# A change to a kernel

A Trainium2 kernel in raw Bass. Each change is traced through the code before it is run; then its result is given, and at the end why.

## The inputs

From the reference program:

~~~python
D_MODEL = 1024
BATCH = 1
SEQ = 1024
DEPTH = 1
DEC_BATCH = 8
DEC_SEQ = 1
PAST_LEN = 8192
PAGE_SIZE = 128
D_POOL = D_MODEL // 2
D_MLSTM = D_MODEL - D_POOL
POOL_WINDOWS = (2, 4, 8, 16)
POOL_GROUPS = len(POOL_WINDOWS)
POOL_GC = D_POOL // POOL_GROUPS
POOL_BUF = max(POOL_WINDOWS) - 1
NH = 4
DH = D_MLSTM // NH
MLSTM_CHUNK = 64
D_FF = 4 * D_MODEL
IN_DIM = D_POOL + 4 * D_MLSTM + 2 * NH
ALPHA = (2.0 * DEPTH) ** 0.25
BETA = (8.0 * DEPTH) ** -0.25
LN_EPS = 1e-5
kernel_name = "hymba_pool_mlstm_deepnorm_step"
_drawn_inputs = setup_inputs
def setup_inputs(seed: int = 0) -> dict:
    key = jax.random.key(seed)
    ks = jax.random.split(key, 24)
    nrm = jax.random.normal
    f32 = jnp.float32
    x_prompt = nrm(ks[0], (BATCH, SEQ, D_MODEL), f32)
    x_sample = nrm(ks[1], (DEC_BATCH, DEC_SEQ, D_MODEL), f32)
    state_pool = nrm(ks[2], (DEPTH, DEC_BATCH, POOL_BUF, D_POOL), f32)
    state_C = 0.5 * nrm(ks[3], (DEPTH, DEC_BATCH, NH, DH, DH), f32)
    state_n = 0.5 * nrm(ks[4], (DEPTH, DEC_BATCH, NH, DH), f32)
    state_m = nrm(ks[5], (DEPTH, DEC_BATCH, NH), f32)
    w_in = nrm(ks[6], (DEPTH, D_MODEL, IN_DIM), f32) * D_MODEL ** -0.5
    i_bias = 0.1 * nrm(ks[7], (DEPTH, NH), f32)
    f_bias = jnp.broadcast_to(jnp.linspace(3.0, 6.0, NH, dtype=f32), (DEPTH, NH)) + 0.1 * nrm(ks[8], (DEPTH, NH), f32)
    b_gate = jnp.concatenate([i_bias, f_bias], axis=-1)
    w_pool = nrm(ks[9], (DEPTH, POOL_GROUPS, POOL_GC, POOL_GC), f32) * POOL_GC ** -0.5
    pool_scale = 1.0 + 0.02 * nrm(ks[10], (DEPTH, D_POOL), f32)
    w_out = nrm(ks[11], (DEPTH, D_MODEL, D_MODEL), f32) * (D_MODEL ** -0.5) * BETA
    ln1_g = 1.0 + 0.02 * nrm(ks[12], (DEPTH, D_MODEL), f32)
    ln1_b = 0.02 * nrm(ks[13], (DEPTH, D_MODEL), f32)
    w_ff1 = nrm(ks[14], (DEPTH, D_MODEL, D_FF), f32) * D_MODEL ** -0.5
    b_ff1 = 0.02 * nrm(ks[15], (DEPTH, D_FF), f32)
    w_ff2 = nrm(ks[16], (DEPTH, D_FF, D_MODEL), f32) * (D_FF ** -0.5) * BETA
    b_ff2 = 0.02 * nrm(ks[17], (DEPTH, D_MODEL), f32)
    ln2_g = 1.0 + 0.02 * nrm(ks[18], (DEPTH, D_MODEL), f32)
    ln2_b = 0.02 * nrm(ks[19], (DEPTH, D_MODEL), f32)
    return {"x_prompt": x_prompt, "x_sample": x_sample,
            "state_pool": state_pool, "state_C": state_C, "state_n": state_n, "state_m": state_m,
            "w_in": w_in, "b_gate": b_gate, "w_pool": w_pool, "pool_scale": pool_scale,
            "w_out": w_out, "ln1_g": ln1_g, "ln1_b": ln1_b, "w_ff1": w_ff1, "b_ff1": b_ff1,
            "w_ff2": w_ff2, "b_ff2": b_ff2, "ln2_g": ln2_g, "ln2_b": ln2_b}
def setup_inputs(seed=0):
    import zlib
    import numpy as np
    out = dict(_drawn_inputs(seed))
    spreads = {}
    factors = {'pool_scale': 21.752,
     'ln1_g': 2.777,
     'b_ff1': 4.704,
     'b_ff2': 18.593,
     'ln2_g': 8.333,
     'ln2_b': 8.223,
     'ln1_b': 6.832}
    for name, (base, spread) in spreads.items():
        noise = np.random.default_rng([zlib.crc32(name.encode()), seed]).standard_normal(out[name].shape)
        drawn = base * np.exp(spread * noise) if base else spread * noise
        out[name] = jnp.asarray(drawn.astype(out[name].dtype))
    for name, factor in factors.items():
        out[name] = (out[name] * factor).astype(out[name].dtype)
    return out
~~~

## The kernel

This version passes the check below. Parts that the changes do not touch are left out, as marked.

~~~python
from contextlib import ExitStack
import concourse.bass as bass
from concourse import mybir
F32, F32R = mybir.dt.float32, mybir.dt.float32r
ACT = mybir.ActivationFunctionType
ALU = mybir.AluOpType
AX = mybir.AxisListType
P = 128
SEQ, NS = 1024, 8
D = 1024
KC = D // P
NT = SEQ + NS
NBLK = 3
BLK = NT // NBLK
NH, DH = 4, 128
# ... lines 16 to 27 left out
UW = 256
ALPHA = 2.0 ** 0.25
EPS = 1e-5
# ... lines 31 to 36 stand in the diff
N_OUT = N_PROJ + NBLK * KC
GATE_ROWS = 36
PAIRS = NCH // 2
def build_layer(nc, a):
    ctx = ExitStack()
    with ctx:
        base = (nc.sbuf_base + 63) // 64 * 64
        R = {}
        def at(name, shape, off, dt=F32):
            size = 4
            for s in shape[1:]:
                size *= s
            R[name] = off + size
            return nc.alloc_sbuf_tensor_at(name, shape, dt, offset=base + off)
        XROW = NT * 4
        o_xh, o_xl, o_r1 = 0, KC * XROW, 2 * KC * XROW
        o_r2 = 3 * KC * XROW
        o_raw = 4 * KC * XROW
        o_wh = o_raw + 2 * KC * UW * 4
        o_wl = o_wh + 2 * KC * UW * 4
        o_att = o_wl + 2 * KC * UW * 4
        XH = at("x_hi", [P, KC, NT], o_xh, F32R)
        XL = at("x_lo", [P, KC, NT], o_xl, F32R)
        Y = at("y_acc", [P, KC, NT], o_r1)
        RAW = at("w_raw", [P, 2, KC * UW], o_raw)
        WH = at("w_hi", [P, 2, KC * UW], o_wh, F32R)
        WL = at("w_lo", [P, 2, KC * UW], o_wl, F32R)
        QKV = [at("qkv0", [P, 3, NT], o_r2 + 3 * XROW), at("qkv1", [P, 3, NT], o_r2)]
# ... lines 65 to 67 left out
        TB = at("win_b", [P, 8 + NT], o_r2 + 3 * XROW + 16384)
# ... lines 69 to 71 left out
        SR = [at(f"s_raw{q}", [P, KC, UW], o_raw + SLOT * q) for q in range(2)]
        SRL = [at(f"s_raw_lo{q}", [P, KC, UW], o_raw + SLOT * q, F32R) for q in range(2)]
        SS = [at(f"s_sum{q}", [P, 3, 4 * P], o_raw + SLOT * q + 8192) for q in range(2)]
        SSL = [at(f"s_sum_lo{q}", [P, 3, 4 * P], o_raw + SLOT * q + 8192, F32R) for q in range(2)]
        SH = [at(f"s_hi{q}", [P, 4, 4 * P], o_raw + SLOT * q + 14336, F32R) for q in range(2)]
# ... lines 77 to 79 left out
        XHS = at("x_hi_raw", [P, KC, NT], o_xh)
        XLS = at("x_lo_raw", [P, KC, NT], o_xl)
# ... lines 82 to 89 left out
        row = lambda name, ch: at(name, [P, NT], o_r1 + ch * XROW)
# ... lines 91 to 94 left out
        def put(name, shape, dt=F32):
            t = at(name, shape, cur[0], dt)
            cur[0] = (R[name] + 31) // 32 * 32
            return t
# ... lines 99 to 105 left out
        INV = put("inv_count", [P, 16])
# ... lines 107 to 110 left out
        QI = put("q_inter", [P, 2, P])
        HN = put("h_nat", [P, 2, P])
# ... lines 113 to 119 stand in the diff
        ST = put("sample_tmp", [P, 10, NH, NS])
        o_end = cur[0] - 256
        LNT = at("ln_stats", [P, 3, 20], o_end)
        IDN = put("identity", [P, P])
        CST = put("const_T", [P, 92])
# ... lines 125 to 131 stand in the diff
        RP = at("state_qC", [P, P], R["probs"] - 1024)
        HC = at("h_blk", [P, 2, 4, BLK], o_fa + 4096)
# ... lines 134 to 148 left out
        two = [ctx.enter_context(nc.psum_tensor(f"bank{i}", [P, 2, 512], F32)) for i in range(4)]
        bank = [two[i // 2][:, i % 2, :] for i in range(8)]
        PA, PC, PD = [two[2], two[0]], two[3], two[1]
        B_, S_, T_, D_, N_ = bank[3:8]
        def sem(name):
            return ctx.enter_context(nc.semaphore(name))
        raw_in = [sem("raw_in0"), sem("raw_in1")]
        hi_done, lo_done = sem("hi_done"), sem("lo_done")
        gemm_done, gemm_read = sem("gemm_done"), sem("gemm_read")
        x_in = [sem(f"x_in{t}") for t in range(len(TILES))]
        small_in, bias_in, consts = sem("small_in"), sem("bias_in"), sem("consts")
        xT_ready, x_hi, x_lo = sem("xT_ready"), sem("x_hi_done"), sem("x_lo_done")
        stT_ready, stT_read = sem("stT_ready"), sem("stT_read")
        act_row, dve_row = sem("act_row"), sem("dve_row")
# ... lines 163 to 188 stand in the diff
        relu_even, relu_22, sq_even, sq_22, sq_21, t_out = (
# ... lines 190 to 205 left out
        def wslot(t, s):
            return t[:, (s + 1) % 2, :].rearrange("p (k n) -> p k n", k=KC)
# ... lines 208 to 250 left out
        def at_unit(j, r):
# ... lines 252 to 258 stand in the diff
            return plane.rearrange("p x y -> p (x y)").rearrange("p (b h) -> p h b", h=NH)
        def blk(b):
            return slice(BLK * b, BLK * (b + 1))
# ... lines 262 to 273 left out
        RAW_AT = []
# ... lines 275 to 277 left out
        def outputs_to(u):
            return N_GATE + 6 * u if u < U_OUT else N_PROJ + 2 * (u - U_OUT + 1)
# ... lines 280 to 298 left out
        def gap_pair(u, i):
            gap = 6 * (u - 3) + i
            return (gap % 3, gap // 3) if gap >= 0 else (None, None)
# ... lines 302 to 309 left out
        def _(sp):
# ... lines 311 to 314 left out
            for t in range(3, len(TILES)):
                token_dma(sp, XNAT[0:TILES[t][1], t, :], a["x_prompt"], a["x_sample"], t, True, x_in[t])
            def load_rows(d):
# ... lines 318 to 331 stand in the diff
                    sp.dma_start(slot, w_in_v[:, :, UW * j:UW * (j + 1)]).then_inc(raw_in[u % 2], 16)
                else:
# ... lines 334 to 347 stand in the diff
                sp.dma_start(wslot(RAW, s), w1_v[:, :, UW * i:UW * (i + 1)]).then_inc(raw_in[s % 2], 16)
            def load_unit(j, r):
                sp.dma_start(SR[r][:, :, :], w1_v[:, :, bass.ds(j * (2 * UW) + UW * (NCL + r), UW)]).then_inc(s_in[r], 16)
# ... lines 351 to 457 left out
        def _(pool):
# ... lines 459 to 466 left out
            for name, n in (("ln1_g", 8), ("ln1_b", 8), ("b_ff2", 8), ("pool_scale", 4), ("b_ff1", 32)):
                pool.dma_start(CN[r:r + n, :], a[name][0].rearrange("(n p) -> n p", p=P)).then_inc(small_in, 16)
# ... lines 469 to 475 stand in the diff
                pool.dma_start(SMALL[0:NH, 8:16], a["state_m"][0].rearrange("b h -> h b")).then_inc(bias_in, 16)
# ... lines 477 to 481 left out
# ... lines 482 to 488 stand in the diff
                pool.wait_ge(E_ready, 2 * (p + 1))
# ... lines 490 to 503 left out
            for h in range(NH):
# ... lines 505 to 520 left out
                    keep(h + 1, (2,))
# ... lines 522 to 527 stand in the diff
            pool.dma_start(a["pool_p"][0, 0, :, :], UN[0:NBUF, :]).then_inc(nat_out, 16)
# ... lines 529 to 565 left out
        def _(act):
            A = nc.scalar.activation
            def split_hi(u):
                act.wait_ge(raw_in[u % 2], RAW_AT[u])
                if u >= 2:
                    act.wait_ge(gemm_done, outputs_to(u - 2))
                if u == 0:
                    act.wait_ge(dve_row, ROW_PAD)
                    A(gslot(WH)[:, :, 0:NH], wslot(RAW, 0)[:, :, 0:NH], ACT.Copy)
                    A(gslot(WH)[:, :, 32:32 + NH], wslot(RAW, 0)[:, :, NH:2 * NH], ACT.Copy).then_inc(hi_done, 1)
                else:
                    A(WH[:, (u + 1) % 2, :], RAW[:, (u + 1) % 2, :], ACT.Copy).then_inc(hi_done, 1)
            act.wait_ge(consts, 2)
            A(SMALL[:, 3:4], ONES[:, 0:1], ACT.Copy)
            for s in range(2 * len(TILES)):
                t0, n = TILES[s // 2]
# ... lines 582 to 593 left out
            A(CST[:, :], B_[:, 0:92], ACT.Copy).then_inc(stT_read, 1)
            act.wait_ge(stT_ready, 2)
            A(SPT[:, :, :, :].rearrange("p g b r -> p g (b r)"),
# ... lines 597 to 603 stand in the diff
                if kind == "U":
                    A(Y[:, UCH[u, f], blk(b)], src, ACT.Copy).then_inc(gemm_read, 1)
# ... lines 606 to 626 left out
            A(RC[96:96 + NH, :], TM[0:NH, :], ACT.Exp, scale=-1.0).then_inc(act_row, 1)
            act.wait_ge(dve_row, ROW_W)
# ... lines 629 to 635 stand in the diff
                    A(E[:, i, :], row_slice(p, 0)[:, P * i:P * (i + 1)], ACT.Exp,
                      bias=COLS[:, 2 * j + i, 0, h:h + 1]).then_inc(E_ready, 1)
                act.wait_ge(kvT_ready, p + 1)
                if p:
                    act.wait_ge(num_ready, p)
                A(VA[:, :, 0:DH], T_[:, 256:512].rearrange("p (i n) -> p i n", i=2), ACT.Copy).then_inc(v_ready, 1)
            def divide(p):
                act.wait_ge(r_ready, p + 1)
                if p:
                    act.wait_ge(s_ready, p + 1)
# ... lines 646 to 659 stand in the diff
                    elif part == 2:
                        divide(p)
# ... lines 662 to 664 left out
            def cat_hi_part(b, heads):
                ks = slice(4, 8) if heads else slice(0, 4)
# ... lines 667 to 888 left out
        def _(dve):
            V = nc.vector
            stt = V.scalar_tensor_tensor
            def split_lo(u):
                dve.wait_ge(hi_done, u + 1)
                if u == 0:
                    raw, hi, lo = wslot(RAW, 0), gslot(WH).bitcast(F32), gslot(WL)
                    V.tensor_tensor(lo[:, :, 0:NH], raw[:, :, 0:NH], hi[:, :, 0:NH], ALU.subtract)
                    V.tensor_tensor(lo[:, :, 32:32 + NH], raw[:, :, NH:2 * NH], hi[:, :, 32:32 + NH],
                                    ALU.subtract).then_inc(lo_done, 1)
                else:
                    q = (u + 1) % 2
                    V.tensor_tensor(WL[:, q, :], RAW[:, q, :], WH[:, q, :].bitcast(F32), ALU.subtract).then_inc(lo_done, 1)
# ... lines 902 to 972 left out
            def att1(p):
                h, j, cs = pair(p)
# ... lines 975 to 980 stand in the diff
                V.tensor_tensor(KW[:, :, :], T_[:, 0:256].rearrange("p (i n) -> p i n", i=2),
                                COLS[:, 2 * j:2 * j + 2, 2, h:h + 1].to_broadcast([P, 2, P]), ALU.mult).then_inc(kw_ready, 1)
# ... lines 983 to 988 left out
            def att2(p):
                h, j, _ = pair(p)
# ... lines 991 to 1001 left out
            def att3(p):
                h, j, _ = pair(p)
# ... lines 1004 to 1011 left out
                if p == NPAIR - NH:
                    V.tensor_copy(ST[:, 5:7, :, :].rearrange("p a h b -> p (a h b)"), N_[:, 300:364])
                V.reciprocal(SMALL[:, 36:38], SMALL[:, 34:36]).then_inc(r_ready, 1)
# ... lines 1015 to 1025 stand in the diff
                dve.wait_ge(gemm_read, n_out)
# ... lines 1027 to 1039 stand in the diff
            smp_c = [0]
            def step(ins):
                smp_c[0] += 1
                ins.then_inc(smp, 1)
                dve.wait_ge(smp, smp_c[0])
# ... lines 1045 to 1048 left out
            def q_times_C(x):
# ... lines 1050 to 1056 left out
                if x:
                    step(V.tensor_tensor(PRODQ[:, 0, :], PRODQ[:, 0, :], PRODQ[:, 1, :], ALU.add))
# ... lines 1059 to 1068 stand in the diff
                if u == 6:
                    step(V.tensor_reduce(ROWSEL[:, :, :].rearrange("p b h -> p (b h)"),
# ... lines 1071 to 1074 left out
                if u == 9:
                    dve.wait_ge(smp_kept, 3 * NH)
                    V.tensor_tensor(ST[:, 0, :, :], q_s, k_s, ALU.mult)
# ... lines 1078 to 1089 stand in the diff
            def cat_lo_part(b, heads):
# ... lines 1091 to 1098 stand in the diff
                                ALU.subtract).then_inc(cat_lo, 1)
# ... lines 1100 to 1104 left out
            step(V.tensor_tensor(nq, nq, s_, ALU.add))
            step(V.tensor_tensor(ST[:, 4, :, :], nq, em_s, ALU.max))
# ... lines 1107 to 1113 stand in the diff
            V.tensor_tensor(ST[:, 0, :, :], k_s, dw_s, ALU.mult)
# ... lines 1115 to 1495 left out
        def _(pe):
            def mm(out, lhsT, rhs, start=True, stop=True):
                return nc.tensor.matmul(out, lhsT, rhs, start=start, stop=stop, skip_group_check=True)
# ... lines 1499 to 1533 left out
            pe.wait_ge(lo_done, 1)
            gates(0)
# ... lines 1536 to 1542 stand in the diff
                last = tr(S_[:, P * g:P * g + NS * NBUF], SPN[0:NS * NBUF, P * g:P * (g + 1)])
            last.then_inc(stT_ready, 1)
            def unit_product(u, f, b, n, ks=range(KC), before=None):
                pe.wait_ge(gemm_read, n - 2)
                cs = slice(P * f, P * (f + 1))
                return split_product(bank[n % 3][:, 0:BLK], lambda k: wslot(WH, u)[:, k, cs], lambda k: wslot(WL, u)[:, k, cs],
                                     lambda k: XH[:, k, blk(b)], lambda k: XL[:, k, blk(b)], ks, before)
            def att1(p):
# ... lines 1551 to 1579 left out
            def att3(p):
                h, j, _ = pair(p)
# ... lines 1582 to 1586 left out
                for i in range(2):
# ... lines 1588 to 1590 left out
                    if c:
                        last = mm(out, QI[:, i, :], CA[:, c % 3, :], False, True)
                if p == NPAIR - NH:
# ... lines 1594 to 1608 stand in the diff
                        for x in range(2):
# ... lines 1610 to 1613 left out
                    part, p = gap_pair(u, i)
                    if part is not None:
                        (att1, att2, att3)[part](p)
                    if u == 9 and i == 1:
                        pe.wait_ge(smp_n, 1)
# ... lines 1619 to 1624 stand in the diff
                    if i == 0:
                        pe.wait_ge(gemm_read, N_PROJ - 2 + b)
# ... lines 1627 to 1631 left out
            def mix_T(t):
                t0, n = TILES[t]
# ... lines 1634 to 1649 left out
            for u in range(U_OUT, U_FFN):
# ... lines 1651 to 1655 left out
                for f in range(2):
# ... lines 1657 to 1669 left out
                    else:
# ... lines 1671 to 1677 stand in the diff
                            norm_T(t - 1)
# ... lines 1679 to 1689 left out
            def product(out, w_hi, w_lo, x_hi_, x_lo_, start, stop):
                for i in range(2):
                    o, ns = out[:, i, 0:HB], slice(HB * i, HB * (i + 1))
                    for k in range(4):
                        mm(o, w_hi(k), x_hi_[:, k, ns], start and k == 0, False)
                        mm(o, w_hi(k), x_lo_[:, k, ns], False, False)
                        last = mm(o, w_lo(k), x_hi_[:, k, ns], False, stop and k == 3)
                last.then_inc(up_done, 1)
# ... lines 1698 to 1819 left out
~~~

## The check

Each version is built for the chip and then run in the instruction-level simulator with its race detector on. The run must end, and the outputs must be finite and agree with the reference within bounds. A version can fail by a data race, a semaphore race, a deadlock, NaN or inf, wrong values, a read of memory that it has not written, or a refusal by the build. The simulator fills memory that was never written with NaN and refuses most reads of bytes that still belong to an earlier tile. The race detector takes semaphore waits and drains, with what follows from them, as order. Queue order serves between TensorE's matmuls and transposes, except in the row-tile case below; on another engine it does not order a compute instruction's write after an earlier compute instruction's read, whatever the distance. It also counts as data races, when nothing orders them, two engines on one PSUM bank and 32-partition quadrant, reads included; two matmuls from different row tiles of one tiling mode into one bank and quadrant; and two Pool instructions in which different Q7 cores both read or both write the same 16 partitions, the cores being counted from each operand's start partition. A wait on an engine's compute instruction covers its earlier compute instructions. Most reads of SBUF or PSUM bytes last written under another tensor's name are refused, padding included.

## Change 1, to the kernel above

~~~diff
--- before.py
+++ after.py
@@ -31,6 +31,8 @@
 TILES = [(BLK * b + P * j, min(P, BLK - P * j)) for b in range(NBLK) for j in range(3)]
 PROJ = [("A", 0), ("B", 0), ("A", 1), ("B", 1), ("A", 2), ("B", 2), ("A", 3), ("B", 3), ("U", 1), ("U", 0)]
 U_OUT = 1 + len(PROJ)
+SU0, SU1 = 3, 9
+NPP = 8
 U_FFN = U_OUT + NBLK * (D // UW)
 N_GATE = NBLK
 N_PROJ = N_GATE + 6 * len(PROJ)
@@ -113,7 +115,8 @@
         VA = put("v_aug", [P, 2, DH + 1])
         CA = put("state_ring", [P, 3, DH + 1])
         WP = put("w_pool_sb", [P, 4, P])
-        BR = put("rows_bc", [P, 3, 2, 4 * P])
+        BR = put("rows_bc", [P, 2, 2, 4 * P])
+        BX = put("t4_place_b", [P, 2, 4 * P])
         TA = put("win_a", [P, 8 + NT])
         ROWSEL = put("row_of_state", [P, NS, NH])
         IW = put("state_decay", [P, 8])
@@ -125,7 +128,19 @@
         SMALL = put("small", [P, 64])
         TAIL = SMALL[:, 49:64]
         assert base + cur[0] <= nc.sbuf_usable_end, (base + cur[0], nc.sbuf_usable_end)
-        o_ring = R["rows_bc"] - 4 * P * 8
+        o_ring = R["t4_place_b"] - 4 * P * 8
+        WS = at("w_sum", [P, 2, KC * UW], o_wl)
+        RL = at("w_raw_lo", [P, 2, KC * UW], o_raw, F32R)
+        o_t3 = o_r2 + 6 * XROW
+        def t_rows(name, rows, off):
+            return at(name, [P, rows, BLK], off), at(name + "_r", [P, rows, BLK], off, F32R)
+        TY, TYR = t_rows("t_rows", 12, o_r1)
+        TR, TRR = t_rows("t_rows_b", 6, o_t3)
+        TW, TWR = t_rows("t_rows_c", 3, R["win_a"] - 4 * (8 + NT))
+        TB4, TB4R = t_rows("t_rows_d", 2, o_ring)
+        TP, TPR = t_rows("t_row_e", 1, R["w_pool_sb"] - 4 * 4 * P)
+        T_HI = {2: [(TYR, 0, 4, 0)], 3: [(TYR, 8, 4, 0)], 4: [(TRR, 4, 2, 0), (TB4R, 0, 2, 2)]}
+        T_LO = {2: [(TYR, TY, 4, 4, 0)], 3: [(TRR, TR, 0, 4, 0)], 4: [(TWR, TW, 0, 3, 0), (TPR, TP, 0, 1, 3)]}
         SN = at("sample_rows_nat", [P, 3, P], o_ring)
         VS = at("state_v", [P, P], R["decay"] - 1024)
         QKS = at("state_qk", [P, 2, 32], R["decay"] - 512)
@@ -163,26 +178,30 @@
         colT, colT_read = sem("colT"), sem("colT_read")
         pool_step, smp_kept, wsum_ready = sem("pool_step"), sem("smp_kept"), sem("wsum_ready")
         s_ready, kvT_ready = sem("s_ready"), sem("kvT_ready")
-        rows_out, bc_in = sem("rows_out"), [sem(f"bc_in{x}") for x in range(3)]
+        rows_out, bc_in = sem("rows_out"), [sem(f"bc_in{x}") for x in range(2)]
         dC_ready, num_ready = sem("dC_ready"), sem("num_ready")
         E_ready, Em_ready, v_ready = sem("E_ready"), sem("Em_ready"), sem("v_ready")
         hn_ready, P_ready, kw_ready, qi_ready = sem("hn_ready"), sem("P_ready"), sem("kw_ready"), sem("qi_ready")
         C_ready, den_ready, r_ready, y_ready = sem("C_ready"), sem("den_ready"), sem("r_ready"), sem("y_ready")
         ncol_ready, state_out = sem("ncol_ready"), sem("state_out")
-        c_in, prod_ready, smp_num = sem("c_in"), sem("prod_ready"), sem("smp_num")
+        ps_sum, ps_hi, ps_lo = sem("ps_sum"), sem("ps_hi"), sem("ps_lo")
+        ps_done, ps_added = sem("ps_done"), sem("ps_added")
+        tx_sum, tx_hi, tx_lo, b12_out, b12_in = dve_row, act_row, wsum_ready, x_in[0], x_in[1]
+        T_SUM0, T_HI0, T_LO0 = 11, 6, 4
+        c_in, prod_ready = sem("c_in"), sem("prod_ready")
         sn_out, qk_in, vs_in, qC_ready = sem("sn_out"), sem("qk_in"), sem("vs_in"), sem("qC_ready")
         smp, smp_y, smp_n = sem("smp_step"), sem("smp_y"), sem("smp_n")
         kvs_T, kvs_read = sem("kvs_T"), sem("kvs_read")
         C_new, c_out = sem("C_new"), sem("c_out")
-        win_step, pooled, mixed, mixed_read = sem("win_step"), sem("pooled"), sem("mixed"), sem("mixed_read")
+        pooled, mixed, mixed_read = sem("pooled"), sem("mixed"), sem("mixed_read")
         nat_T, nat_read, nat_out, outs = sem("nat_T"), sem("nat_read"), sem("nat_out"), sem("outs")
-        cat_hi, cat_lo, heads0_hi = sem("cat_hi"), sem("cat_lo"), sem("heads0_hi")
+        cat_hi, cat_lo = sem("cat_hi"), sem("cat_lo")
         xn_in = [sem("xn_in0"), sem("xn_in1")]
         mixT_ready, res_done, ln_stats, ln_sqrt, ln_numbers, ln_norm = (
             sem("mixT_ready"), sem("res_done"), sem("ln_stats"), sem("ln_sqrt"), sem("ln_numbers"), sem("ln_norm"))
         nT_ready, xv_ready, x1_hi, x1_lo = (
             sem("nT_ready"), sem("xv_ready"), sem("x1_hi"), sem("x1_lo"))
-        bf_ready, relu_c, sq_c = sem("bf_ready"), sem("relu_c"), sem("sq_c")
+        bf_ready, sq_c = sem("bf_ready"), sem("sq_c")
         s_in, s_hi, s_sum, s_lo = [sem("s_in0"), sem("s_in1")], sem("s_hi"), sem("s_sum"), sem("s_lo")
         t_sum, t_hi, t_lo = sem("t_sum"), sem("t_hi"), sem("t_lo")
         up_done, up_copied, up_added = sem("up_done"), sem("up_copied"), sem("up_added")
@@ -252,7 +271,39 @@
             return lambda k, c: j * (2 * k) + (k * r + c)
         rows_d = nc.dram_tensor("gate_rows_d", (2, NH, SEQ), F32, kind="Internal").ap()
         def row_slice(p, g):
-            return BR[:, p // 2 % 3, g, 2 * P * (p % 2):2 * P * (p % 2 + 1)]
+            return BR[:, p // 2 % 2, g, 2 * P * (p % 2):2 * P * (p % 2 + 1)]
+        b12_d = nc.dram_tensor("x_block1_d", (2, P, 4, BLK), F32, kind="Internal").ap()
+        def by_seven(u):
+            return SU0 <= u < SU1
+        def at_su(u):
+            return lambda k, c: k * (u - SU0) + c
+        def chain_block(u, i):
+            return (1, 0, 2)[i % 3] if u == SU0 - 1 else i % 3
+        def prep_gap(u):
+            return 2 if SU0 - 1 <= u <= SU1 else None
+        def t_at(x, lo, k):
+            for t, r0, n, k0 in (((r, r0, n, k0) for r, _, r0, n, k0 in T_LO[x]) if lo else T_HI[x]):
+                if k0 <= k < k0 + n:
+                    return t[:, r0 + k - k0, :]
+        def t_groups(x):
+            cuts = sorted({k for _, _, n, k0 in T_HI[x] for k in (k0, k0 + n)} | {k for _, _, _, n, k0 in T_LO[x] for k in (k0, k0 + n)})
+            return list(zip(cuts[:-1], cuts[1:]))
+        def t_part(x, lo, k0, k1, raw=False):
+            for row in T_LO[x] if lo else T_HI[x]:
+                t = row[0] if not (lo and raw) else row[1]
+                r0, n, s = row[-3:]
+                if s <= k0 and k1 <= s + n:
+                    return t[:, r0 + k0 - s:r0 + k1 - s, :]
+        def lo_groups(x):
+            return [(row[-1], row[-1] + row[-2]) for row in T_LO[x]]
+        N_TSUM = {x: T_SUM0 + c for x, c in ((3, 3), (2, 5), (4, 5 + 2 * len(lo_groups(4))), (1, 8 + 2 * len(lo_groups(4))))}
+        N_THI = {x: T_HI0 + c for x, c in ((3, 1), (2, 2), (4, 2 + len(t_groups(4))), (1, 3 + len(t_groups(4))))}
+        def quarter(u, x):
+            return wslot(RAW, u)[:, 4 * (x % 2):4 * (x % 2) + 4, P * (x // 2):P * (x // 2 + 1)]
+        def place(t, u, x, n=1):
+            return t[:, (u + 1) % 2, 512 * x:512 * (x + n)]
+        def by_k(ap):
+            return ap.rearrange("p (k n) -> p k n", n=P)
         sn_d = nc.dram_tensor("sample_rows_d", (3, NS * NH, DH), F32, kind="Internal").ap()
         state_v = lambda x, q: x[0].rearrange("b h d e -> (b h) d e")[:, 32 * q:32 * (q + 1), :]
         def in_rows(plane):
@@ -318,14 +369,23 @@
                 h, t0 = d // 2, 4 * P * (d % 2)
                 if d == 0:
                     sp.wait_ge(rows_out, 32)
-                elif d >= 3:
-                    sp.wait_ge(E_ready, 4 * (d - 2))
-                    sp.wait_ge(qi_ready, 2 * (d - 2))
+                elif d >= 2:
+                    sp.wait_ge(E_ready, 4 * (d - 1))
+                    sp.wait_ge(qi_ready, 2 * (d - 1))
                 for g in range(2):
-                    sp.dma_start(BR[:, d % 3, g, :], rows_d[g, h:h + 1, t0:t0 + 4 * P].to_broadcast([P, 4 * P])).then_inc(bc_in[d % 3], 16)
+                    sp.dma_start(BR[:, d % 2, g, :], rows_d[g, h:h + 1, t0:t0 + 4 * P].to_broadcast([P, 4 * P])).then_inc(bc_in[d % 2], 16)
+            def block1(t, x):
+                return t[:, 0:4, blk(1)], b12_d[x]
             for u in range(1, U_OUT):
                 kind, j = PROJ[u - 1]
-                if u >= 2:
+                if u == SU0 - 1:
+                    sp.wait_ge(x_lo, 2 * len(TILES))
+                    for x, t in enumerate((XHS, XLS)):
+                        sb, dr = block1(t, x)
+                        sp.dma_start(dr, sb).then_inc(b12_out, 16)
+                if by_seven(u - 2):
+                    sp.wait_ge(gemm_done, outputs_to(u - 2))
+                elif u >= 2:
                     sp.wait_ge(lo_done, u - 1)
                 slot = wslot(RAW, u)
                 if kind == "U":
@@ -334,14 +394,18 @@
                     for s in range(2):
                         c = 512 + 512 * s + DH * j + (1024 if kind == "B" else 0)
                         sp.dma_start(slot[:, :, P * s:P * (s + 1)], w_in_v[:, :, c:c + P]).then_inc(raw_in[u % 2], 16)
-                if u >= 4:
-                    load_rows(u - 4)
+                if u >= 3:
+                    load_rows(u - 3)
+                if u == SU1:
+                    sp.wait_ge(b12_out, 48)
+                    sp.wait_ge(ps_done, NPP * (SU1 - 1 - SU0) + 5)
+                    for x, t in enumerate((XHS, XLS)):
+                        sb, dr = block1(t, x)
+                        sp.dma_start(sb, dr).then_inc(b12_in, 16)
             for u in range(U_OUT, U_FFN):
                 j = (u - U_OUT) % (D // UW)
                 sp.wait_ge(lo_done, u - 1)
                 sp.dma_start(wslot(RAW, u), w_out_v[:, :, UW * j:UW * (j + 1)]).then_inc(raw_in[u % 2], 16)
-                if u == U_OUT:
-                    load_rows(7)
             for i in range(NCL):
                 s = U_FFN + i
                 sp.wait_ge(lo_done, s - 1)
@@ -469,7 +533,6 @@
                 r += n
             pool.dma_start(CN[r:r + 32, :], a["state_n"][0].rearrange("b h d -> (b h) d")).then_inc(small_in, 16)
             pool.dma_start(SPN[0:NS * NBUF, :], a["state_pool"][0].rearrange("b r c -> (b r) c")).then_inc(small_in, 16)
-            pool.dma_start(WP[:, :, :], a["w_pool"][0].rearrange("g c d -> c g d")).then_inc(small_in, 16)
             with nc.allow_non_contiguous_dma(reason="a few words"):
                 pool.dma_start(SMALL[0:NH, 0:1], a["b_gate"][0:1, 0:NH].rearrange("a h -> h a")).then_inc(bias_in, 16)
                 pool.dma_start(SMALL[0:NH, 1:2], a["b_gate"][0:1, NH:2 * NH].rearrange("a h -> h a")).then_inc(bias_in, 16)
@@ -482,7 +545,7 @@
             pool.dma_start(a["pool_s"][0, :, 0:NBUF - 1, :], a["state_pool"][0, :, 1:NBUF, :]).then_inc(outs, 16)
             def keep(h, js):
                 for j in js:
-                    pool.wait_ge(gemm_read, N_GATE + 12 * h + 3 * j + 3)
+                    pool.wait_ge(gemm_read, N_GATE + 12 * h + (4, 6, 10)[j])
                     G.tensor_copy(in_rows(SM[:, j, :, :])[:, h, :] if j == 1 else SM[:, j, h, :],
                                   QKV[h % 2][:, j, sa]).then_inc(smp_kept, 1)
             def mask(p):
@@ -522,6 +585,8 @@
                 final_state(h)
                 if h == NH - 2:
                     pool.wait_ge(num_ready, PAIRS * (NH - 1))
+                    pool.wait_ge(gemm_done, outputs_to(SU1 - 1))
+                    pool.dma_start(WP[:, :, :], a["w_pool"][0].rearrange("g c d -> c g d")).then_inc(small_in, 16)
                     for q in range(4):
                         pool.dma_start(C0[32 * q:32 * (q + 1), :, :], state_v(a["state_C"], q)).then_inc(c_in, 16)
             pool.wait_ge(nat_read, 1)
@@ -597,7 +662,7 @@
               S_[:, :].rearrange("p (g n) -> p g n", g=4)[:, :, 0:NS * NBUF], ACT.Copy).then_inc(stT_read, 1)
             def evac(u, i):
                 kind, j = PROJ[u - 1]
-                f, b = i // 3, i % 3
+                f, b = i // 3, chain_block(u, i)
                 n = N_GATE + 6 * (u - 1) + i
                 act.wait_ge(gemm_done, n + 1)
                 src = bank[n % 3][:, 0:BLK]
@@ -629,7 +694,7 @@
             A(RC[64:64 + NH, :], TBS[0:NH, :], ACT.Exp).then_inc(act_row, 1)
             def decay_and_v(p):
                 h, j, _ = pair(p)
-                act.wait_ge(bc_in[p // 2 % 3], 32 * (p // 6 + 1))
+                act.wait_ge(bc_in[p // 2 % 2], 32 * (p // 4 + 1))
                 if p:
                     act.wait_ge(P_ready, p)
                 for i in range(2):
@@ -646,14 +711,97 @@
                 for i in range(2):
                     A(HN[:, i, :], N_[:, 129 * i:129 * i + P], ACT.Copy, scale=SMALL[:, 36 + i:37 + i])\
                         .then_inc(hn_ready, 1)
+            def ps_hi_12(v):
+                act.wait_ge(raw_in[v % 2], RAW_AT[v])
+                act.wait_ge(gemm_done, outputs_to(v - 2))
+                A(by_k(place(WH, v, 0, 2)), wslot(RAW, v)[:, :, 0:P], ACT.Copy).then_inc(ps_hi, 1)
+            def ps_hi_34(v):
+                act.wait_ge(ps_sum, at_su(v)(4, 2))
+                A(place(WH, v, 2, 2), place(WS, v, 0, 2), ACT.Copy).then_inc(hi_done, 1)
+            def ps_out(u, f, b):
+                kind, j = PROJ[u - 1]
+                if kind == "B" and f:
+                    return Y[:, 4 + j, blk(b)]
+                return QKV[j % 2][:, f if kind == "A" else 2, blk(b)]
+            def seven(u):
+                n, n0 = at_su(u), N_GATE + 6 * (u - 1)
+                kind, j = PROJ[u - 1]
+                k_scale = DH ** -0.5 if kind == "A" else 1.0
+                last = ACT.Sigmoid if kind == "B" else ACT.Copy
+                def copy(f, b, src, func=ACT.Copy):
+                    A(ps_out(u, f, b), src[:, 0:BLK], func, scale=k_scale if f else 1.0).then_inc(gemm_read, 1)
+                def part(i):
+                    x, p = gap_pair(u, i)
+                    if x == 0:
+                        decay_and_v(p)
+                    elif x == 2:
+                        divide(p)
+                act.wait_ge(ps_done, n(NPP, 2))
+                if kind == "A" and j >= 2:
+                    act.wait_ge(smp_kept, 3 * (j - 1))
+                copy(0, 0, bank[0])
+                part(0)
+                act.wait_ge(ps_done, n(NPP, 3))
+                act.wait_ge(ps_sum, n(4, 3))
+                A(place(WH, u, 0), place(WS, u, 3), ACT.Copy).then_inc(ps_hi, 1)
+                act.wait_ge(ps_done, n(NPP, 4))
+                copy(0, 1, bank[0])
+                act.wait_ge(ps_sum, n(4, 4))
+                A(place(WH, u, 2), place(WS, u, 2), ACT.Copy).then_inc(ps_hi, 1)
+                part(1)
+                act.wait_ge(ps_done, n(NPP, 5))
+                copy(1, 1, bank[2])
+                A(by_k(place(WH, u, 3)), quarter(u, 2), ACT.Copy).then_inc(ps_hi, 1)
+                act.wait_ge(gemm_done, n0 + 1)
+                copy(0, 2, bank[3])
+                A(by_k(place(WH, u, 1)), quarter(u, 3), ACT.Copy).then_inc(ps_hi, 1)
+                part(2)
+                prep_hi(u, 2)
+                part(3)
+                prep_hi(u, 3)
+                act.wait_ge(ps_done, n(NPP, 8))
+                copy(1, 0, bank[0], last)
+                part(4)
+                if kind == "B":
+                    act.wait_ge(ps_added, n(3, 2))
+                    A(ps_out(u, 1, 1), ps_out(u, 1, 1), ACT.Sigmoid)
+                act.wait_ge(gemm_done, n0 + 6)
+                copy(1, 2, bank[3], last)
+                part(5)
+            def prep_hi(u, i):
+                if i == prep_gap(u):
+                    if by_seven(u + 1):
+                        ps_hi_12(u + 1)
+                    else:
+                        split_hi(u + 1)
+                elif prep_gap(u) == i - 1 and by_seven(u + 1):
+                    ps_hi_34(u + 1)
+            def t_hi_parts(i):
+                if i == 2:
+                    act.wait_ge(tx_sum, N_TSUM[2])
+                    for x in (3, 2):
+                        A(t_part(x, False, 0, 4), t_part(x, True, 0, 4, True), ACT.Copy).then_inc(tx_hi, 1)
+                elif i == 3:
+                    act.wait_ge(tx_sum, N_TSUM[4])
+                    for k0, k1 in t_groups(4):
+                        A(t_part(4, False, k0, k1), t_part(4, True, k0, k1, True), ACT.Copy).then_inc(tx_hi, 1)
+                elif i == 5:
+                    act.wait_ge(tx_sum, N_TSUM[1])
+                    A(XH[:, 0:4, blk(1)], XLS[:, 0:4, blk(1)], ACT.Copy).then_inc(tx_hi, 1)
             for u in range(1, U_OUT):
-                if u > 1:
+                if u > 1 and prep_gap(u) is None:
                     split_hi(u + 1)
                 if u == 3:
                     act.wait_ge(colT_read, 2)
                     act.wait_ge(consts, 3)
+                if by_seven(u):
+                    seven(u)
+                    continue
                 for i in range(3 if u == 1 else 0, 6):
                     evac(u, i)
+                    prep_hi(u, i)
+                    if u == SU0 - 1:
+                        t_hi_parts(i)
                     part, p = gap_pair(u, i)
                     if part == 0:
                         decay_and_v(p)
@@ -975,6 +1123,8 @@
                 dve.wait_ge(E_ready, 2 * (p + 1))
                 if p:
                     dve.wait_ge(num_ready, p)
+                if j == 0 and h:
+                    dve.wait_ge(ps_added, 3 * (2 * h + 3 - SU0))
                 V.tensor_tensor(QI[:, :, :].rearrange("p i n -> p (i n)"), QKV[h % 2][:, 0, cs], row_slice(p, 1),
                                 ALU.mult).then_inc(qi_ready, 1)
                 dve.wait_ge(v_ready, p + 1)
@@ -1015,11 +1165,6 @@
                 if j == PAIRS - 1:
                     dve.wait_ge(C_ready, NCH * (h + 1))
                     V.tensor_copy(NO[:, 32 + h:33 + h], CA[:, NCH % 3, DH:DH + 1]).then_inc(ncol_ready, 1)
-            win_n = [0]
-            def win(ins):
-                win_n[0] += 1
-                ins.then_inc(win_step, 1)
-                dve.wait_ge(win_step, win_n[0])
             def window(g, n_out):
                 w = WINDOWS[g]
                 u = Y[:, g, :]
@@ -1027,13 +1172,13 @@
                 V.tensor_copy(US[:, g, :], u[:, SEQ - NBUF:NT])
                 V.tensor_copy(TA[:, 8:9], u[:, 0:1])
                 V.tensor_tensor(ST[:, 9, 0, :], WSUM[:, g, :], u[:, sa], ALU.add)
-                win(V.tensor_tensor(TA[:, 9:8 + SEQ], u[:, 1:SEQ], u[:, 0:SEQ - 1], ALU.add))
+                step(V.tensor_tensor(TA[:, 9:8 + SEQ], u[:, 1:SEQ], u[:, 0:SEQ - 1], ALU.add))
                 src, dst, d = TA, TB, 2
                 while d < w:
-                    win(V.tensor_tensor(dst[:, 8:8 + SEQ], src[:, 8:8 + SEQ], src[:, 8 - d:8 - d + SEQ], ALU.add))
+                    step(V.tensor_tensor(dst[:, 8:8 + SEQ], src[:, 8:8 + SEQ], src[:, 8 - d:8 - d + SEQ], ALU.add))
                     src, dst, d = dst, src, 2 * d
-                win(V.tensor_tensor(TAIL[:, 0:w - 1], src[:, 8:8 + w - 1], INV[:, 0:w - 1], ALU.mult))
-                win(V.tensor_tensor(TAIL[:, 0:w - 1], TAIL[:, 0:w - 1], u[:, 0:w - 1], ALU.subtract))
+                step(V.tensor_tensor(TAIL[:, 0:w - 1], src[:, 8:8 + w - 1], INV[:, 0:w - 1], ALU.mult))
+                step(V.tensor_tensor(TAIL[:, 0:w - 1], TAIL[:, 0:w - 1], u[:, 0:w - 1], ALU.subtract))
                 V.tensor_copy(u[:, 0:w - 1], TAIL[:, 0:w - 1])
                 stt(u[:, w - 1:SEQ], src[:, 8 + w - 1:8 + SEQ], 1.0 / w, u[:, w - 1:SEQ], ALU.mult, ALU.subtract)
                 stt(u[:, sa], ST[:, 9, 0, :], 1.0 / w, u[:, sa], ALU.mult, ALU.subtract).then_inc(pooled, 1)
@@ -1059,10 +1204,118 @@
                     V.tensor_tensor(RP[:, :], RP[:, :], PRODQ[:, 0, :], ALU.add).then_inc(qC_ready, 1)
                 else:
                     V.tensor_tensor(RP[:, :], PRODQ[:, 0, :], PRODQ[:, 1, :], ALU.add).then_inc(qC_ready, 1)
+            def ps_sums(v):
+                n = at_su(v)
+                dve.wait_ge(raw_in[v % 2], RAW_AT[v])
+                dve.wait_ge(gemm_done, outputs_to(v - 2))
+                w11, w12, w21, w22 = (quarter(v, x) for x in range(4))
+                S2, S1, S4, S3 = (by_k(place(WS, v, x)) for x in range(4))
+                V.tensor_tensor(S1, w21, w22, ALU.add).then_inc(ps_sum, 1)
+                dve.wait_ge(ps_sum, n(4, 1))
+                V.tensor_tensor(S2, S1, w11, ALU.subtract).then_inc(ps_sum, 1)
+                V.tensor_tensor(S3, w11, w21, ALU.subtract).then_inc(ps_sum, 1)
+                dve.wait_ge(ps_sum, n(4, 2))
+                V.tensor_tensor(S4, w12, S2, ALU.subtract).then_inc(ps_sum, 1)
+            def ps_lo_12(v):
+                dve.wait_ge(ps_hi, at_su(v)(5, 1))
+                dve.wait_ge(ps_sum, at_su(v)(4, 4))
+                V.tensor_tensor(wslot(RL, v)[:, :, 0:P], wslot(RAW, v)[:, :, 0:P], by_k(place(WH, v, 0, 2)).bitcast(F32),
+                                ALU.subtract).then_inc(ps_lo, 1)
+            def ps_lo_34(v):
+                dve.wait_ge(hi_done, v + 1)
+                V.tensor_tensor(place(WL, v, 0, 2), place(WS, v, 0, 2), place(WH, v, 2, 2).bitcast(F32),
+                                ALU.subtract).then_inc(lo_done, 1)
+            def ps_lo_sum(u, c, x, hi):
+                dve.wait_ge(ps_hi, at_su(u)(5, c))
+                V.tensor_tensor(place(WL, u, x), place(WS, u, x), place(WH, u, hi).bitcast(F32), ALU.subtract).then_inc(ps_lo, 1)
+            def ps_lo_raw(u, c, x, hi):
+                dve.wait_ge(ps_hi, at_su(u)(5, c))
+                lo = wslot(RL, u)[:, 4 * (x % 2):4 * (x % 2) + 4, P * (x // 2):P * (x // 2 + 1)]
+                V.tensor_tensor(lo, quarter(u, x), by_k(place(WH, u, hi)).bitcast(F32), ALU.subtract).then_inc(ps_lo, 1)
+            def ps_add(u, c, f, b, product, copied, src):
+                kind, j = PROJ[u - 1]
+                dve.wait_ge(ps_done, at_su(u)(NPP, product))
+                dve.wait_ge(gemm_read, N_GATE + 6 * (u - 1) + copied)
+                if kind == "B" and f:
+                    y = Y[:, 4 + j, blk(b)]
+                else:
+                    y = QKV[j % 2][:, f if kind == "A" else 2, blk(b)]
+                stt(y, src[:, 0:BLK], DH ** -0.5 if kind == "A" and f else 1.0, y, ALU.mult, ALU.add).then_inc(ps_added, 1)
+            def prep_lo(u, i):
+                if i == prep_gap(u):
+                    if by_seven(u + 1):
+                        ps_sums(u + 1)
+                    else:
+                        split_lo(u + 1)
+                elif i - 1 == prep_gap(u) and by_seven(u + 1):
+                    ps_lo_12(u + 1)
+                elif i - 2 == prep_gap(u) and by_seven(u + 1):
+                    ps_lo_34(u + 1)
+            def seven(u, part):
+                part(0)
+                ps_add(u, 1, 0, 0, 2, 1, bank[1])
+                ps_lo_sum(u, 2, 3, 0)
+                part(1)
+                ps_lo_sum(u, 3, 2, 2)
+                ps_lo_raw(u, 4, 2, 3)
+                part(2)
+                ps_lo_raw(u, 5, 3, 1)
+                prep_lo(u, 2)
+                ps_add(u, 2, 1, 1, 6, 3, bank[0])
+                part(3)
+                ps_add(u, 3, 0, 1, 7, 2, bank[2])
+                prep_lo(u, 3)
+                part(4)
+                prep_lo(u, 4)
+                part(5)
+            tx_n = [T_SUM0]
+            def t_step(out, x0, x1, op):
+                dve.wait_ge(tx_sum, tx_n[0])
+                V.tensor_tensor(out, x0, x1, op).then_inc(tx_sum, 1)
+                tx_n[0] += 1
+            def x_at(lo, half, b, k0=0, k1=4):
+                return (XL if lo else XH)[:, 4 * half + k0:4 * half + k1, blk(b)].bitcast(F32)
+            def t_sums(i):
+                if i == 0:
+                    t3 = t_part(3, True, 0, 4, True)
+                    t_step(t3, x_at(1, 1, 1), x_at(1, 0, 1), ALU.subtract)
+                    t_step(t3, t3, x_at(0, 1, 1), ALU.add)
+                    t_step(t3, t3, x_at(0, 0, 1), ALU.subtract)
+                elif i == 1:
+                    dve.wait_ge(rows_out, 32)
+                    t2 = t_part(2, True, 0, 4, True)
+                    t_step(t2, t_part(3, True, 0, 4, True), x_at(0, 0, 0), ALU.add)
+                    t_step(t2, t2, x_at(1, 0, 0), ALU.add)
+                elif i == 2:
+                    for k0, k1 in lo_groups(4):
+                        t_step(t_part(4, True, k0, k1, True), x_at(0, 1, 0, k0, k1), t_part(2, True, k0, k1, True), ALU.subtract)
+                    for k0, k1 in lo_groups(4):
+                        t = t_part(4, True, k0, k1, True)
+                        t_step(t, t, x_at(1, 1, 0, k0, k1), ALU.add)
+                elif i == 3:
+                    dve.wait_ge(tx_hi, N_THI[2])
+                    for x in (3, 2):
+                        V.tensor_tensor(t_part(x, True, 0, 4), t_part(x, True, 0, 4, True), t_part(x, False, 0, 4).bitcast(F32),
+                                        ALU.subtract).then_inc(tx_lo, 1)
+                elif i == 4:
+                    dve.wait_ge(gemm_done, N_GATE + 6 * (SU0 - 2) + 4)
+                    dve.wait_ge(b12_out, 48)
+                    t1 = XLS[:, 0:4, blk(1)]
+                    t_step(t1, t1, x_at(1, 0, 0), ALU.subtract)
+                    t_step(t1, t1, x_at(0, 0, 1), ALU.add)
+                    t_step(t1, t1, x_at(0, 0, 0), ALU.subtract)
+                elif i == 5:
+                    dve.wait_ge(tx_hi, N_THI[4])
+                    for k0, k1 in t_groups(4):
+                        V.tensor_tensor(t_part(4, True, k0, k1), t_part(4, True, k0, k1, True),
+                                        t_part(4, False, k0, k1).bitcast(F32), ALU.subtract).then_inc(tx_lo, 1)
+                    dve.wait_ge(tx_hi, N_THI[1])
+                    V.tensor_tensor(XL[:, 0:4, blk(1)], XLS[:, 0:4, blk(1)], x_at(0, 0, 1), ALU.subtract).then_inc(tx_lo, 1)
             for u in range(1, U_OUT):
-                if u > 1:
+                if u > 1 and prep_gap(u) is None:
                     split_lo(u + 1)
                 if u == 2:
+                    t_sums(0)
                     gate_columns()
                     dve.wait_ge(colT_read, 3)
                     dve.wait_ge(wsum_ready, 4)
@@ -1078,12 +1331,22 @@
                     step(V.tensor_tensor(in_rows(ST[:, 2, :, :]), q_s, iw_s, ALU.mult))
                     V.tensor_tensor(ST[:, 1, :, :], n0T, in_rows(ST[:, 2, :, :]), ALU.mult).then_inc(prod_ready, 1)
                     V.tensor_tensor(in_rows(ST[:, 8, :, :]), v_s, dw_s, ALU.mult).then_inc(smp_n, 1)
+                    dve.wait_ge(gemm_done, outputs_to(SU1 - 1))
                     V.memset(TA[:, 0:8], 0.0)
-                    win(V.memset(TB[:, 0:8], 0.0))
-                for i in range(6):
+                    step(V.memset(TB[:, 0:8], 0.0))
+                def att_part(i):
                     part, p = gap_pair(u, i)
                     if part is not None:
                         (att1, att2, att3)[part](p)
+                if by_seven(u):
+                    seven(u, att_part)
+                    continue
+                for i in range(6):
+                    att_part(i)
+                    if u > 1:
+                        prep_lo(u, i)
+                    if u == SU0 - 1 and i:
+                        t_sums(i)
                     if u >= 9 and i in (3, 5):
                         window(UCH[u, i // 4], N_GATE + 6 * (u - 1) + (3 if i == 3 else 6))
             gate_h(NPAIR - 1)
@@ -1091,8 +1354,7 @@
                 ks = slice(4, 8) if heads else slice(0, 4)
                 if heads and b == 0:
                     dve.wait_ge(y_ready, NPAIR)
-                    V.tensor_copy(XH[:, ks, blk(b)], Y[:, ks, blk(b)]).then_inc(heads0_hi, 1)
-                    dve.wait_ge(heads0_hi, 1)
+                    step(V.tensor_copy(XH[:, ks, blk(b)], Y[:, ks, blk(b)]))
                 else:
                     dve.wait_ge(cat_hi, 5 if (b, heads) == (2, True) else 2 * b + (0 if heads or b == 2 else 1))
                 V.tensor_tensor(XL[:, ks, blk(b)], Y[:, ks, blk(b)], XH[:, ks, blk(b)].bitcast(F32),
@@ -1107,7 +1369,7 @@
             step(stt(nq, nq, -1.0, ST[:, 4, :, :], ALU.mult, ALU.max))
             step(V.reciprocal(ST[:, 4, :, :], nq))
             def sample_rows():
-                dve.wait_ge(smp_num, 1)
+                dve.wait_ge(kvs_T, 2)
                 step(V.tensor_tensor(num, N_[:, 264:296].rearrange("p (b h) -> p h b", h=NH), ST[:, 3, :, :], ALU.add))
                 step(V.tensor_tensor(num, num, ST[:, 4, :, :], ALU.mult))
                 V.tensor_tensor(Y[:, 4:8, sa], Y[:, 4:8, sa], num, ALU.mult).then_inc(smp_y, 1)
@@ -1536,7 +1798,7 @@
             x_tiles(5, 9)
             gates(1)
             gates(2)
-            pe.wait_ge(small_in, 16 * 8)
+            pe.wait_ge(small_in, 16 * 7)
             pe.wait_ge(x_lo, 2 * len(TILES))
             tr(B_[:, 0:92], CN[0:92, :]).then_inc(stT_ready, 1)
             for g in range(4):
@@ -1594,15 +1856,81 @@
                     pe.wait_ge(prod_ready, 1)
                     last = mm(N_[:, 300:364], ONES[:, :], ST[:, 0:2, :, :].rearrange("p a h b -> p (a h b)"))
                 last.then_inc(num_ready, 1)
+            def seven(u):
+                n, n0 = at_su(u), N_GATE + 6 * (u - 1)
+                first = u == SU0
+                hi = lambda x: lambda k: place(WH, u, x)[:, P * k:P * (k + 1)]
+                sum_lo = lambda x: lambda k: place(WL, u, x)[:, P * k:P * (k + 1)]
+                raw_lo = lambda x: lambda k: wslot(RL, u)[:, 4 * (x % 2) + k, P * (x // 2):P * (x // 2 + 1)]
+                x_of = lambda half, b: (lambda k: XH[:, 4 * half + k, blk(b)], lambda k: XL[:, 4 * half + k, blk(b)])
+                t_of = lambda x: (lambda k: t_at(x, False, k), lambda k: t_at(x, True, k))
+                def product(b, w_hi, w_lo, xs, start, stop):
+                    for k in range(4):
+                        o = bank[b][:, 0:BLK]
+                        mm(o, w_hi(k), xs[0](k), start and k == 0, False)
+                        mm(o, w_hi(k), xs[1](k), False, False)
+                        last = mm(o, w_lo(k), xs[0](k), False, stop and k == 3)
+                    return last
+                def part(i):
+                    x, p = gap_pair(u, i)
+                    if x is not None:
+                        (att1, att2, att3)[x](p)
+                pe.wait_ge(ps_lo, n(5, 1))
+                if first:
+                    pe.wait_ge(gemm_read, n0 - 1)
+                product(1, hi(1), raw_lo(1), x_of(1, 0), True, True).then_inc(ps_done, 1)
+                pe.wait_ge(gemm_read, n0 - 1)
+                product(0, hi(0), raw_lo(0), x_of(0, 0), True, False).then_inc(ps_done, 1)
+                if not first:
+                    pe.wait_ge(ps_added, n(3, 0))
+                part(0)
+                pe.wait_ge(gemm_read, n0)
+                product(3, hi(0), raw_lo(0), x_of(0, 2), True, False).then_inc(ps_done, 1)
+                pe.wait_ge(lo_done, u + 1)
+                pe.wait_ge(gemm_read, n0 + 1)
+                if first:
+                    pe.wait_ge(tx_lo, T_LO0 + 2)
+                product(0, hi(2), sum_lo(0), t_of(2), False, False).then_inc(ps_done, 1)
+                part(1)
+                if first:
+                    pe.wait_ge(tx_lo, T_LO0 + N_THI[1] - T_HI0)
+                product(2, hi(3), sum_lo(1), x_of(0, 1), True, False).then_inc(ps_done, 1)
+                product(3, hi(1), raw_lo(1), x_of(1, 2), False, True).then_inc(gemm_done, 1)
+                part(2)
+                pe.wait_ge(ps_lo, n(5, 2))
+                pe.wait_ge(gemm_read, n0 + 2)
+                product(0, hi(0), sum_lo(3), t_of(3), False, False).then_inc(ps_done, 1)
+                pe.wait_ge(ps_lo, n(5, 3))
+                pe.wait_ge(gemm_read, n0 + 3)
+                product(2, hi(2), sum_lo(2), x_of(1, 1), False, True).then_inc(ps_done, 1)
+                part(3)
+                pe.wait_ge(ps_lo, n(5, 4))
+                pe.wait_ge(gemm_read, n0 + 4)
+                product(3, hi(3), raw_lo(2), x_of(0, 2), True, False)
+                pe.wait_ge(ps_lo, n(5, 5))
+                pe.wait_ge(ps_added, n(3, 2))
+                product(0, hi(1), raw_lo(3), t_of(4), False, True).then_inc(ps_done, 1)
+                part(4)
+                product(3, hi(1), raw_lo(3), x_of(1, 2), False, True).then_inc(gemm_done, 5)
+                part(5)
             for u in range(1, U_OUT):
-                pe.wait_ge(lo_done, u + 1)
                 if u == 3:
                     pe.wait_ge(colT_read, 3)
                     pe.wait_ge(consts, 3)
+                if by_seven(u):
+                    seven(u)
+                    continue
+                pe.wait_ge(lo_done, u + 1)
                 for i in range(6):
                     n = N_GATE + 6 * (u - 1) + i
                     f = UCH[u, i // 3] % 2 if u >= 9 else i // 3
-                    unit_product(u, f, i % 3, n).then_inc(gemm_done, 1)
+                    if u == SU1:
+                        if i == 0:
+                            pe.wait_ge(gemm_read, n - 1)
+                            pe.wait_ge(ps_added, 3 * (SU1 - SU0))
+                        elif i == 1:
+                            pe.wait_ge(b12_in, 48)
+                    unit_product(u, f, chain_block(u, i), n).then_inc(gemm_done, 1)
                     if u == 2 and i == 1:
                         pe.wait_ge(dve_row, ROW_RX)
                         pe.wait_ge(stT_read, 2)
@@ -1619,6 +1947,7 @@
                         for x, rows in enumerate((ST[:, 2, :, :], SM[:, 1, :, :], ST[:, 8, :, :])):
                             last = tr(B_[0:32, P * x:P * (x + 1)], rows.rearrange("p x y -> p (x y)"))
                         last.then_inc(kvs_T, 1)
+            pe.wait_ge(small_in, 16 * 8)
             for i, g in enumerate((3, 2, 1, 0)):
                 pe.wait_ge(pooled, i + 1)
                 for b in range(NBLK):
@@ -1671,7 +2000,7 @@
                         t = 3 * (b - 1) + j
                         if (b, j, f) == (1, 0, 1):
                             pe.wait_ge(qC_ready, 4)
-                            mm(N_[:, 264:296], RP[:, :], ROWSEL[:, :, :].rearrange("p b h -> p (b h)")).then_inc(smp_num, 1)
+                            mm(N_[:, 264:296], RP[:, :], ROWSEL[:, :, :].rearrange("p b h -> p (b h)")).then_inc(kvs_T, 1)
                         if f == 0 and j < 3:
                             mix_T(t)
                         elif f == 1 and j >= 1:
~~~

### Trace

1. Hunks in diff order.
- Constants `SU0, SU1 = 3, 9`, `NPP = 8`.
- `BR` goes from three slots to two, and `BX` is added.
- New aliases: `WS`, `RL`, `TY/TYR`, `TR/TRR`, `TW/TWR`, `TB4`, `TP`.
- Semaphores `ps_*` are added. `dve_row`, `act_row`, `wsum_ready`, `x_in[0]` and `x_in[1]` are reused.
- Helpers for the seven-product units.
- SP: block 1 of x is saved to `b12_d` and restored, and load waits change.
- Pool: `keep` counts change, and the `WP` load moves.
- ACT: `seven`, `prep_hi`, `t_hi_parts`.
- DVE: `ps_*`, `t_sums`; `win` becomes `step`.
- PE: `seven` on banks 0 to 3, and `small_in` counts.

2. Space. `BR` was 3·2·512·4 = 12288 bytes; now `BR` is 8192 and `BX` 4096, the same sum. `o_ring` is the start of `BX`, the old address. `TB4` takes 2·1376 = 2752 of 4096 and `TP` 1376 of `WP`'s 2048. `TW` takes 4128 of `TA`'s 4160. `TR` takes 6·1376 = 8256, exactly two rows of 4128 after the six of `QKV`. `TY` takes four rows of r1. No growth.

3. `BR` ring. Slot d is loaded at SP unit d+3. For d = 2 it waits `E_ready` 4 and `qi_ready` 2 (pairs 0 and 1, slot 0). For d = 7 it waits 24 and 12. ACT waits `bc_in[p // 2 % 2]` at 32·(p // 4 + 1): pair 4 waits 64, after two loads into slot 0. These close.

4. Algebra. Quarters are W11, W12, W21, W22; the sums are S1 = W21+W22, S2 = S1−W11, S3 = W11−W21, S4 = W12−S2.
- `t_sums` gives T3 = X22−X12, T2 = T3+X11, T4 = X21−T2, T1 = X12−X11.
- Bank 0 holds W11·X11, then +S2·T2, +S3·T3, +W22·T4. Bank 2 holds S1·T1, then +S4·X22.
- Output (0,0) adds bank 1. Output (1,1) is bank 2 at product 5 plus bank 0 at product 6. Output (0,1) is bank 0 at product 4 plus bank 2 at product 7. Each is the right Winograd sum.

5. Counts per unit. `ps_done` is 1 to 8. `ps_hi` is one from `ps_hi_12` and four in `seven`, so 5; `ps_lo` is 5, `ps_sum` 4, `ps_added` 3. `gemm_done` is 1+5 and `gemm_read` six copies. `hi_done` and `lo_done` gain one each from `ps_hi_34` and `ps_lo_34`. For u = 3, `n(5,1)` = 1; for u = 8 the last `ps_done` is 48. They agree.

6. `WH` reuse. Place 0 is replaced after `ps_done` 3, the last W11 read; place 2 after product 4; place 3 after product 5; place 1 after `gemm_done` n0+1. Each follows PE's last read. `RL` overwrites `RAW` only after `ps_hi` and `ps_sum` of the same data. `ps_sums(v)` writes `WS` after `gemm_done, outputs_to(v - 2)`. These close.

7. Banks. PE rewrites bank 0 for product 6 after `gemm_read` n0+2, and for product 8 after `ps_added` n(3,2). Bank 1 in the next unit follows that same wait, bank 2 follows `ps_added` n(3,0), and bank 3 follows `gemm_read` n0 and n0+4. No conflict in the printed lines. Bank 3 is also `B_`; its printed uses are before unit 3 or at unit 9.

8. t counters. `tx_sum` runs 11 → 14 (T3), 16 (T2), 20 (T4), 23 (T1); `N_TSUM[1]` = 11+8+4 = 23. `t_groups(4)` has cuts 0, 2, 3, 4, so three groups; `tx_hi` runs 6 → 8, 11, 12, and `tx_lo` 4 → 6, 9, 10. PE waits 6 and then 10. That `dve_row` stands at 11 beforehand rests on lines left out.

9. Deadlock. `t_sums(4)` waits `gemm_done` through i = 3 of unit 2 and `b12_out` 48 = 16+32; SP issues those copies once `x_lo` is complete. SP at unit 9 waits `ps_done` 45, the last read of T1, which needs nothing that SP issues afterwards. PE waits `b12_in` 48 before block 1 of unit 9. No cycle. Pool's `WP` load waits for unit 8, and PE needs the eighth `small_in` only after all units, so that closes too.

10. Who wrote each new read's bytes, under that name? `WS`, `RL`, the `TR/TRR` family and `TB4R` are each written and read under one name: raw sums under `TR`, low parts under `TRR`, high parts read through `.bitcast(F32)`. `ps_lo_sum` reads `WS` place 3 as written. These close.

11. Same question for `XHS` and `XLS`. They are separate tensors: `XHS = at("x_hi_raw", ...)` at `o_xh`, while `XH = at("x_hi", ...)` has the same bytes. `unit_product` reads `XH[:, k, blk(b)]` and `XL` for block 1 in unit 1, so those bytes must by then have been written as `x_hi` and `x_lo`; the writers stand in lines left out. No printed line rewrites them under the raw names before SP at unit 2 runs `for x, t in enumerate((XHS, XLS))` with `sp.dma_start(dr, sb)`. That DMA reads `x_hi_raw` bytes last written under `x_hi`, which the check refuses.

12. The pattern repeats. `t_step(t1, t1, x_at(1, 0, 0), ALU.subtract)` has `t1 = XLS[:, 0:4, blk(1)]` as its first input, while `XL` holds the last write. T3's first step, by contrast, reads both inputs through `x_at`, the tensor's own name. At unit 9 the DMA `sp.dma_start(sb, dr)` writes `XHS` and `XLS`, and PE then reads `XH` and `XL` in `unit_product`. The `b12_in` wait orders this but does not change the name. `A(XH[:, 0:4, blk(1)], XLS[...])` is sound by itself, because T1 was stored under `XLS`.

13. Remaining places. `att1` waits `ps_added` 6·h before reading `QKV`: 6 for h = 1, units 3 and 4. `keep` waits 4, 6 and 10, the counts of block 2 for q, k and v in the new order. `kvs_T` goes to 2 for the old `smp_num`. The memsets of `TA` and `TB` follow `outputs_to(SU1 - 1)`. These close.

14. Weighing. Arithmetic, counts, banks and waits all close where printed. What remains is the cross-name read, present on every schedule and first met at SP's copy of block 1 in unit 2. The residual doubt is that the writers of x are in lines left out. The forecast is a refused read of bytes that belong to another tensor.

Verdict before the run: it reads memory that it has not written, or goes out of bounds (chance of passing: 38 in 100).

### Result

The version read memory that it had not written, or went out of bounds.

~~~text
RuntimeError: Attempt to read data for sbuf tensor x_hi_raw_74 (id: 31) accessed memory that's potentially conflicting with
  - x_hi_49 (line 52, 
~~~

## Trying a fix

Steps 11 and 12 found it: the message, cut after `line 52,`, refuses `x_hi_raw_74` on bytes of `x_hi_49`, SP's block 1 save. The repair needs own-name reads there and in T1's first step; restored raw bytes need DVE copies into `XH` and `XL`.

~~~diff
--- before.py
+++ after.py
@@ -381,7 +381,7 @@
                 if u == SU0 - 1:
                     sp.wait_ge(x_lo, 2 * len(TILES))
-                    for x, t in enumerate((XHS, XLS)):
+                    for x, t in enumerate((XH, XL)):
                         sb, dr = block1(t, x)
-                        sp.dma_start(dr, sb).then_inc(b12_out, 16)
+                        sp.dma_start(dr, sb.bitcast(F32)).then_inc(b12_out, 16)
                 if by_seven(u - 2):
                     sp.wait_ge(gemm_done, outputs_to(u - 2))
@@ -1302,5 +1302,5 @@
                     dve.wait_ge(b12_out, 48)
                     t1 = XLS[:, 0:4, blk(1)]
-                    t_step(t1, t1, x_at(1, 0, 0), ALU.subtract)
+                    t_step(t1, x_at(1, 0, 1), x_at(1, 0, 0), ALU.subtract)
                     t_step(t1, t1, x_at(0, 0, 1), ALU.add)
                     t_step(t1, t1, x_at(0, 0, 0), ALU.subtract)
@@ -1335,4 +1335,7 @@
                     V.memset(TA[:, 0:8], 0.0)
                     step(V.memset(TB[:, 0:8], 0.0))
+                    dve.wait_ge(b12_in, 48)
+                    V.tensor_copy(XH[:, 0:4, blk(1)], XHS[:, 0:4, blk(1)])
+                    V.tensor_copy(XL[:, 0:4, blk(1)], XLS[:, 0:4, blk(1)]).then_inc(tx_lo, 1)
                 def att_part(i):
                     part, p = gap_pair(u, i)
@@ -1930,5 +1933,5 @@
                             pe.wait_ge(ps_added, 3 * (SU1 - SU0))
                         elif i == 1:
-                            pe.wait_ge(b12_in, 48)
+                            pe.wait_ge(tx_lo, T_LO0 + N_THI[1] - T_HI0 + 1)
                     unit_product(u, f, chain_block(u, i), n).then_inc(gemm_done, 1)
                     if u == 2 and i == 1:
~~~

Each printed cross-name read now has a writer under its own name. `tx_lo` goes from 10 to 11 only after unit 8, past PE's waits for 6 and 10, and SP's restore waits for nothing DVE does in unit 9, so no cycle appears. The in-place copies keep the values. The risk is a second fault in left-out lines, such as a later user of a reused semaphore or a row alias. Chance of passing: 66 in 100.

The patched version passed the check.

The message names `x_hi` alone, which in the printed code is the save's read. The pass shows that the reads as mended are accepted, and not that T1's first step or the restored bytes would each have been refused. On a chip, where the patched version was not run, those two mends move the same bytes: they quiet the check. The try's "restored raw bytes need DVE copies" is too strong: by the code, a restore into `XH` and `XL` through `.bitcast(F32)` would be another place to mend. The copies rewrite equal values, so they too only satisfy the check, and DVE's unit 9 now waits for the restore, an overlap given up. No hunk ran alone.

## Why change 1 failed

The rule comes from the check: most reads of SBUF or PSUM bytes last written under another tensor's name are refused, DMA sources and DVE inputs such as these included. Before the change these bytes met the rule because the printed readers of block 1, such as `unit_product`, used `XH` and `XL`, the writers' names. By the code, addresses and 4-byte elements at the save and in T1's first step are the same under either name, so only the checker objects.

The trace in hindsight. Step 11 decided it. The writers of x stand in left-out lines; step 11 inferred their names from `unit_product`, and the message settles that for `x_hi`. Step 8 left open whether `dve_row` stands at 11 beforehand; the patched version keeps that code, so the simulator accepts it. Step 12's further crossings were not reached in the failing run. In the patched version T1's first step reads `XL`, and the restore still writes the raw names, but DVE copies it into `XH` and `XL` before PE reads block 1.

To carry over. When a change adds a read or a write of bytes that tensors of different names share, wholly or in part, check for each read of them, DMA sources and the reads after a restore included, under which name the bytes were last written.
